# A change to a kernel

A Trainium2 kernel in raw Bass. Each change is traced through the code before it is run; then its result is given, and at the end why.

## The inputs

From the reference program:

~~~python
D_MODEL = 1024
BATCH = 1
SEQ = 512
DEPTH = 2
N_A_LAYERS = DEPTH // 2
N_B_LAYERS = DEPTH - N_A_LAYERS
CONV_WIDTH = 2 * D_MODEL
CONV_KERNEL = 31
N_HEADS = 16
QK_NOPE_DIM = 128
QK_ROPE_DIM = 64
V_HEAD_DIM = 128
KV_LORA_RANK = D_MODEL // 4
Q_LORA_RANK = D_MODEL // 2
ROPE_THETA = 10000.0
Q_BLOCK = 128
LN_EPS = 1e-5
RMS_EPS = 1e-6
MASK_VALUE = -1e30
kernel_name = "yoco_conformer_conv_mla_deepnorm"
_drawn_inputs = setup_inputs
def setup_inputs(seed: int = 0) -> dict:
    key = jax.random.key(seed)
    ks = jax.random.split(key, 20)
    f32 = jnp.float32
    beta = (8.0 * DEPTH) ** -0.25
    E = CONV_WIDTH
    HV = N_HEADS * V_HEAD_DIM
    def dense(k, shape, fan_in, scale=1.0):
        return jax.random.normal(k, shape, f32) * (scale * fan_in ** -0.5)
    def gain(k, shape):
        return 1.0 + 0.02 * jax.random.normal(k, shape, f32)
    def small(k, shape):
        return 0.02 * jax.random.normal(k, shape, f32)
    return {
        "x": jax.random.normal(ks[0], (BATCH, SEQ, D_MODEL), f32),
        "positions": jnp.broadcast_to(jnp.arange(SEQ, dtype=jnp.int32), (BATCH, SEQ)),
        "ln_g": gain(ks[1], (DEPTH, D_MODEL)),
        "ln_b": small(ks[2], (DEPTH, D_MODEL)),
        "a_w_in": dense(ks[3], (N_A_LAYERS, D_MODEL, 3 * E), D_MODEL),
        "a_b_in": small(ks[4], (N_A_LAYERS, 3 * E)),
        "a_conv_w": dense(ks[5], (N_A_LAYERS, CONV_KERNEL, E), CONV_KERNEL),
        "a_conv_b": small(ks[6], (N_A_LAYERS, E)),
        "a_norm_g": gain(ks[7], (N_A_LAYERS, E)),
        "a_norm_b": small(ks[8], (N_A_LAYERS, E)),
        "a_w_out": dense(ks[9], (N_A_LAYERS, E, D_MODEL), E, beta),
        "a_b_out": small(ks[10], (N_A_LAYERS, D_MODEL)),
        "kv_w_down": dense(ks[11], (D_MODEL, KV_LORA_RANK + QK_ROPE_DIM), D_MODEL),
        "kv_norm_g": gain(ks[12], (KV_LORA_RANK,)),
        "kv_w_uk": dense(ks[13], (KV_LORA_RANK, N_HEADS, QK_NOPE_DIM), KV_LORA_RANK),
        "kv_w_uv": dense(ks[14], (KV_LORA_RANK, N_HEADS, V_HEAD_DIM), KV_LORA_RANK),
        "b_w_in": dense(ks[15], (N_B_LAYERS, D_MODEL, Q_LORA_RANK + HV), D_MODEL),
        "b_q_norm_g": gain(ks[16], (N_B_LAYERS, Q_LORA_RANK)),
        "b_w_uq": dense(ks[17], (N_B_LAYERS, Q_LORA_RANK, N_HEADS, QK_NOPE_DIM + QK_ROPE_DIM), Q_LORA_RANK),
        "b_w_out": dense(ks[18], (N_B_LAYERS, HV, D_MODEL), HV, beta),
    }
def setup_inputs(seed=0):
    import zlib
    import numpy as np
    out = dict(_drawn_inputs(seed))
    spreads = {}
    factors = {'a_b_in': 8.0,
     'a_conv_b': 8.0,
     'a_norm_g': 8.0,
     'a_norm_b': 8.0,
     'a_b_out': 4.085,
     'kv_norm_g': 8.0,
     'b_q_norm_g': 8.0}
    for name, (base, spread) in spreads.items():
        noise = np.random.default_rng([zlib.crc32(name.encode()), seed]).standard_normal(out[name].shape)
        drawn = base * np.exp(spread * noise) if base else spread * noise
        out[name] = __import__('jax').numpy.asarray(drawn.astype(out[name].dtype))
    for name, factor in factors.items():
        out[name] = (out[name] * factor).astype(out[name].dtype)
    return out
~~~

## The kernel

This version passes the check below. Parts that the changes do not touch are left out, as marked.

~~~python
from contextlib import ExitStack
import numpy as np
import concourse.bass as bass
from concourse import mybir
F32 = mybir.dt.float32
F32R = mybir.dt.float32r
I32 = mybir.dt.int32
ALU = mybir.AluOpType
ACT = mybir.ActivationFunctionType
P = 128
BANK = 512
DEPTH = 2
D_MODEL = 1024
SEQ = 512
CONV_WIDTH = 2 * D_MODEL
TAPS = 31
PAD = TAPS - 1
N_HEADS = 16
NOPE = 128
ROPE = 64
V_DIM = 128
KV_RANK = D_MODEL // 4
Q_RANK = D_MODEL // 2
ALPHA = (2.0 * DEPTH) ** 0.25
# ... lines 25 to 30 left out
KD = D_MODEL // P
CT = CONV_WIDTH // P
RT = SEQ // P
KQ = Q_RANK // P
KV = KV_RANK // P
PAIRS = N_HEADS // 2
# ... lines 37 to 42 stand in the diff
LAT0 = OUT0 + CT
LATENTS = KV + 1 + KQ
ROPE_CHUNK = LAT0 + KV
BZ0 = LAT0 + LATENTS
FIN0 = BZ0 + N_HEADS
RAW_SLOTS = 2
SLOTS = 4
RESIDENT = SLOTS
UV = 0
QR = UV + KV * 2 * V_DIM
UK = QR + KQ * 2 * ROPE
QN = UK + KV * 2 * NOPE
BUNDLE = QN + KQ * 2 * NOPE
BUNDLE_PARTS = ((UV, UK), (UK, BUNDLE))
# ... lines 57 to 61 left out
V_QG = V_KVG + KV
V_ALL = V_QG + KQ
# ... lines 64 to 69 left out
def wait(eng, semaphore, value):
    if not isinstance(value, int) or value > 0:
        eng.wait_ge(semaphore, value)
def trunk_kernel(nc, x, positions, ln_g, ln_b, a_w_in, a_b_in, a_conv_w, a_conv_b, a_norm_g,
# ... lines 74 to 78 left out
    w_out_a = a_w_out.rearrange("a (k p) n -> (a k) p n", p=P)
    w_down = kv_w_down.rearrange("(k p) n -> p k n", p=P)
    w_in_b = b_w_in.rearrange("a (k p) n -> p (a k) n", p=P)
    w_out_b = b_w_out.rearrange("a (k p) n -> (a k) p n", p=P)
# ... lines 83 to 85 left out
    with ExitStack() as ctx:
# ... lines 87 to 94 left out
        def at(name, base, offset_words, shape, dtype=F32):
            return nc.alloc_sbuf_tensor_at(name, shape, dtype, offset=base + 4 * offset_words)
# ... lines 97 to 101 left out
        TILE = SEQ
        reg_x = region(8 * TILE)
        reg_xt = region(16 * TILE)
        reg_u = region(CT * (SEQ + PAD))
        reg_acc = region(CT * TILE)
        reg_z = region(CT * TILE)
# ... lines 108 to 119 left out
        bn = own("bn", [P, RT, HALVES, 6])
# ... lines 121 to 130 left out
        w_raw = [at(f"w_raw{i}", reg_w, i * CHUNK, [P, CHUNK]) for i in range(RAW_SLOTS)]
        w_hi = [at(f"w_hi{i}", reg_w, (RAW_SLOTS + i) * CHUNK, [P, CHUNK], F32R) for i in range(SLOTS)]
        w_lo = [at(f"w_lo{i}", reg_w, (RAW_SLOTS + SLOTS + i) * CHUNK, [P, CHUNK], F32R)
# ... lines 134 to 162 left out
        res = at("res", reg_xt, 0, [P, RT, D_MODEL])
        ln_rows = at("ln_rows", reg_xt, 8 * TILE, [P, 3, D_MODEL])
        ln_rows_b = at("ln_rows_b", reg_x, 0, [P, 2, D_MODEL])
# ... lines 166 to 184 left out
        gate = at("gate", reg_z, 0, [P, N_HEADS, SEQ])
# ... lines 186 to 191 left out
        qr_lo = at("qr_lo", reg_u, 15 * TILE, [P, SEQ], F32R)
        qr_stack = [[at(f"qr_stack{i}_{e}", reg_e, (2 * i + e) * TILE, [P, SEQ], F32R) for e in range(2)]
                    for i in range(2)]
        head_rows = (slice(0, ROPE), slice(ROPE, 2 * ROPE))
        bundle_raw = at("bundle_raw", reg_xt, 8 * TILE, [P, BUNDLE])
        prob_at = [0, 1, 3, 6]
        def bundle_tiles(name, slot, places):
            return [at(f"{name}{slot}_{n}", base, offset, [P, hi - lo], F32R)
                    for n, ((base, offset), (lo, hi)) in enumerate(zip(places, BUNDLE_PARTS))]
# ... lines 201 to 207 left out
        def piece(parts, lo, hi):
            n = 0 if hi <= UK else 1
            return parts[n][:, lo - BUNDLE_PARTS[n][0]:hi - BUNDLE_PARTS[n][0]]
        score_order = (3, 2, 1, 0)
        score_bank = (0, 3, 1, 0)
        turn_groups = ((3, ((3, 0),), 1), (1, ((1, 0),), 3), (2, ((2, 0), (0, 3 * P)), 4))
# ... lines 214 to 221 stand in the diff
        w_landed = [sem(f"w_landed{i}") for i in range(RAW_SLOTS)]
        w_hi_ready, w_lo_ready, w_used = sem("w_hi_ready"), sem("w_lo_ready"), sem("w_used")
        ident_ready, consts_ready = sem("ident_ready"), sem("consts_ready")
        vec_turned, taps_turned, vec_ready = sem("vec_turned"), sem("taps_turned"), sem("vec_ready")
        taps_hi_ready, taps_lo_ready, taps_ready = sem("taps_hi_ready"), sem("taps_lo_ready"), sem("taps_ready")
        x_turned, xt_hi_ready, xt_lo_ready = sem("x_turned"), sem("xt_hi_ready"), sem("xt_lo_ready")
        table_step, angles_ready, rope_ready = sem("table_step"), sem("angles_ready"), sem("rope_ready")
        evacuated = sem("evacuated")
# ... lines 230 to 238 left out
        var_ready, rstd_cols_ready, rstd_diag_ready, rstd_spread, rstd_ready, stat_step = (
            sem("var_ready"), sem("rstd_cols_ready"), sem("rstd_diag_ready"), sem("rstd_spread"), sem("rstd_ready"),
            sem("stat_step"))
        scaled, silu_done, gated, g_hi_ready, g_lo_ready = (
            sem("scaled"), sem("silu_done"), sem("gated"), sem("g_hi_ready"), sem("g_lo_ready"))
        res_landed, res_scaled, res_ready = sem("res_landed"), sem("res_scaled"), sem("res_ready")
        y_done, y_step, var_row_ready, rstd_row_ready, rstd_step, row_ready = (
            sem("y_done"), sem("y_step"), sem("var_row_ready"), sem("rstd_row_ready"),
# ... lines 247 to 260 left out
        scores_done, masked, neg_top_ready, exp_done, inv_ready, prob_ready = (
            sem("scores_done"), sem("masked"), sem("neg_top_ready"), sem("exp_done"),
            sem("inv_ready"), sem("prob_ready"))
        prob_turned, pt_hi_ready, pt_lo_ready, pv_done, gate_ready = (
            sem("prob_turned"), sem("pt_hi_ready"), sem("pt_lo_ready"), sem("pv_done"), sem("gate_ready"))
# ... lines 266 to 268 left out
        SHARED_TILE = 2
# ... lines 270 to 272 left out
        PROJ_BANK = (7, 5, 6, 7, 5, 5, 6)
# ... lines 274 to 288 left out
        def _(sp):
            def raw_free(c):
                wait(sp, w_hi_ready, c - RAW_SLOTS + 1)
                wait(sp, w_lo_ready, c - RAW_SLOTS + 1)
            def load_columns(slot, source, column):
                sp.dma_start(w_raw[slot][:].rearrange("p (k m) -> p k m", m=P),
                             source[:, :, bass.ds(column, P)]).then_inc(w_landed[slot], 16)
            def load_value_gate(j, first=0):
                for s in range(first, ROUND):
                    for w in range(2):
                        raw_free(2 * ROUND * j + 2 * s + w)
# ... lines 300 to 306 left out
            for row, vector, n in ((V_BIN, a_b_in, 3 * CT), (V_CONVB, a_conv_b, CT),
                                   (V_NG, a_norm_g, CT), (V_NB, a_norm_b, CT), (V_QG, b_q_norm_g, KQ)):
                sp.dma_start(vec_raw[row:row + n, :], vector.rearrange("a (n p) -> (a n) p", p=P)
                             ).then_inc(small_landed, 16)
            sp.dma_start(vec_raw[V_KVG:V_KVG + KV, :], kv_norm_g.rearrange("(n p) -> n p", p=P)
                         ).then_inc(small_landed, 16)
            sp.dma_start(freq[:], rope_freq).then_inc(small_landed, 16)
            sp.dma_start(pos_int[:], positions.broadcast_to([P, SEQ])).then_inc(small_landed, 16)
            load_value_gate(0, 1)
            with sp.Fori(1, ROUNDS) as j:
                load_value_gate(j)
            with sp.Fori(0, ROUNDS) as j:
# ... lines 319 to 336 stand in the diff
                if n < KV:
                    load_columns(c % 2, w_down, n * P)
                elif n == KV:
                    halves = w_raw[c % 2][:].rearrange("p (k b m) -> p b k m", b=2, m=ROPE)
                    for b in range(2):
                        sp.dma_start(halves[:, b], w_down[:, :, KV_RANK:KV_RANK + ROPE]
                                     ).then_inc(w_landed[c % 2], 16)
                else:
                    load_columns(c % 2, w_in_b, (n - KV - 1) * P)
            for i in range(ROUND):
                raw_free(BZ0 + i)
                load_columns((BZ0 + i) % 2, w_in_b, Q_RANK + i * P)
            sp.wait_ge(evacuated, OUT0 + KV + 1)
            for b in range(4):
                sp.dma_start(k_swap[32 * b:32 * b + 32, :], lat[32 * (b ^ 1):32 * (b ^ 1) + 32, KV, :]
                             ).then_inc(k_swapped, 16)
            with sp.Fori(1, ROUNDS - 1) as j:
                for s in range(ROUND):
                    raw_free(BZ0 + ROUND * j + s)
                    load_columns((BZ0 + s) % 2, w_in_b, Q_RANK + (ROUND * j + s) * P)
            def load_bundle(p):
                wait(sp, bundle_hi_ready, 2 * p)
                wait(sp, bundle_lo_ready, 2 * p)
                for off, source in ((UK, w_uk), (UV, w_uv)):
                    sp.dma_start(bundle_raw[:, off:off + KV * 2 * NOPE].rearrange("p (k m) -> p k m", k=KV),
                                 source[:, :, bass.ds(p * 2 * NOPE, 2 * NOPE)]).then_inc(bundle_landed, 16)
# ... lines 363 to 374 left out
            for i in range(N_HEADS - ROUND, N_HEADS):
                if i == N_HEADS - 2:
                    sp.wait_ge(lat_scaled, LATENTS)
                    load_bundle(0)
                raw_free(BZ0 + i)
# ... lines 380 to 388 left out
            with sp.Fori(0, PAIRS // 2 - 1) as i:
                for e in range(1, 3):
                    load_bundle(2 * i + e + 1)
                    swap_rotary(2 * i + e)
                    move_rotary_lo(2 * i + e, e % 2)
# ... lines 394 to 404 stand in the diff
                    sp.dma_start(ln_rows_b[:, 1, :], ln_b[1:2, :].broadcast_to([P, D_MODEL])
                                 ).then_inc(ln_rows_landed, 16)
            for r in range(RT):
                for half in range(HALVES):
                    cols = slice(half * BANK, (half + 1) * BANK)
                    sp.wait_ge(row_ready, HALVES * (RT + r) + half + 1)
                    sp.dma_start(out_rows[:, r, cols], res[:, r, cols]).then_inc(stored, 16)
            sp.wait_ge(stored, 16 * RT * HALVES)
        @block.gpsimd
        def _(pool):
# ... lines 415 to 426 left out
            def split_lo(c, raw, slot):
                pool.wait_ge(w_hi_ready, c + 1)
                wait(pool, w_used, c - SLOTS + 1)
                nc.gpsimd.tensor_tensor(w_lo[slot][:], w_raw[raw][:], w_hi[slot][:].bitcast(F32),
                                        ALU.subtract).then_inc(w_lo_ready, 1)
            def glu(t, slot):
                pool.wait_ge(evacuated, 2 * t + 2)
                nc.gpsimd.tensor_tensor(u[:, bass.ds(t, 1), PAD:].rearrange("p o n -> p (o n)"), val[slot][:], sig[slot][:],
                                        ALU.mult).then_inc(u_ready, 1)
# ... lines 436 to 454 left out
            def conv_matrices(j, part):
                pool.wait_ge(w_used, 2 * ROUND * j - 1)
                lo, hi = (0, TAPS // 2) if part == 0 else (TAPS // 2, TAPS)
                n = hi - lo
                taps = conv_w_hi[:, bass.ds(j * (ROUND * TAPS) - TAPS + lo, n)].bitcast(F32)
                nc.gpsimd.tensor_tensor(diag_hi[:, lo:hi, :],
                                        ident[:].unsqueeze(1).broadcast_to([P, n, P]),
                                        taps.unsqueeze(2).broadcast_to([P, n, P]),
                                        ALU.mult).then_inc(diag_hi_ready, 1)
            def conv_input_lo(j):
                pool.wait_ge(cu_hi_ready, j)
                nc.gpsimd.tensor_tensor(cu_lo[:], u[:, bass.ds(ROUND * j - 1, 1), :].rearrange("p o n -> p (o n)"),
                                        cu_hi[:].bitcast(F32), ALU.subtract).then_inc(cu_lo_ready, 1)
# ... lines 468 to 506 left out
            def turned_lo(q):
                r, half = q // 2, q % 2
                cut = (slice(None), slice(4 * half, 4 * half + 4), slice(r * P, (r + 1) * P))
                pool.wait_ge(ht_hi_ready, q + 1)
                pool.wait_ge(ht_copied, q + 1)
                nc.gpsimd.tensor_tensor(ht_lo[cut], ht_copy[:, q, :].rearrange("p (k n) -> p k n", k=4),
                                        ht_hi[cut].bitcast(F32), ALU.subtract).then_inc(ht_lo_pool, 1)
            def split_bundle_lo(p, slot, part):
                lo, hi = BUNDLE_PARTS[part]
# ... lines 516 to 555 left out
        def _(act):
# ... lines 557 to 585 left out
            def tap_times_u(k, slot):
# ... lines 587 to 589 left out
                nc.scalar.activation(tap_product[slot][:], u[:, SHARED_TILE, bass.ds(k, SEQ)],
                                     ACT.Identity if bias else ACT.Copy,
                                     scale=conv_w[:, bass.ds(k + SHARED_TILE * TAPS, 1)], **bias).then_inc(product_ready, 1)
            def conv_matrices(j, part):
                if part == 0:
                    act.wait_ge(w_used, 2 * ROUND * j - 1)
                for k in range(*((0, TAPS // 2) if part == 0 else (TAPS // 2, TAPS))):
                    nc.scalar.activation(
                        diag_lo[:, k, :], ident[:], ACT.Copy,
                        scale=conv_w_lo[:, bass.ds(j * (ROUND * TAPS) - TAPS + k, 1)].bitcast(F32)
# ... lines 600 to 709 left out
            def split_bundle_hi(p, slot, part):
                lo, hi = BUNDLE_PARTS[part]
# ... lines 712 to 715 left out
            def keep_rotary(p):
                act.wait_ge(proj_done, 7 * p + 1)
                wait(act, qr_lo_ready, 32 * p)
                nc.scalar.activation(qr_raw[:], bank[PROJ_BANK[0]][:], ACT.Copy).then_inc(qr_kept, 1)
            def rotary_hi(p, slot):
                act.wait_ge(qr_rotated, p + 1)
                for e in range(2):
                    rows = head_rows[e]
# ... lines 724 to 771 left out
            def transposed_hi(h):
                for g, (from_bank, group, _) in enumerate(turn_groups):
                    act.wait_ge(prob_turned, 3 * h + g + 1)
                    for b, first in group:
                        nc.scalar.activation(pt_hi[:, 0:b + 1, b * P:(b + 1) * P],
                                             bank[from_bank][:, first:first + (b + 1) * P].rearrange(
                                                 "p (k n) -> p k n", k=b + 1), ACT.Copy).then_inc(pt_hi_ready, 1)
            act.wait_ge(w_used, FIN0)
# ... lines 780 to 788 left out
            def head(g, s):
# ... lines 790 to 800 left out
                else:
                    keep_head(2 * g + s // 2, 1)
                    p = 2 * g + s // 2 + 1
                    if not isinstance(p, int) or p < PAIRS:
                        keep_rotary(p)
                        keep_values(p, (s // 2 + 1) % 2)
# ... lines 807 to 818 stand in the diff
            nc.vector.memset(vsum[:], 0.0).then_inc(sums_cleared, 1)
            for q in range(2 * RT):
                r, half = q // 2, q % 2
                dve.wait_ge(xt_hi_ready, q + 1)
                cut = (slice(None), slice(4 * half, 4 * half + 4), slice(r * P, (r + 1) * P))
                nc.vector.tensor_tensor(xt_lo[cut], bank[q % 4][:].rearrange("p (k n) -> p k n", k=4),
                                        xt_hi[cut].bitcast(F32), ALU.subtract).then_inc(xt_lo_ready, 1)
# ... lines 826 to 832 left out
            chained(nc.vector.tensor_scalar(angle[:], pos[:], freq[:, 0:1], None, ALU.mult))
            chained(nc.vector.tensor_scalar(turns[:], angle[:], 1.0 / TWO_PI, ROUNDER, ALU.mult, ALU.add))
            chained(nc.vector.tensor_scalar(turns[:], turns[:], -ROUNDER, None, ALU.add))
            for part in (PI_A, PI_B, PI_C):
                chained(nc.vector.scalar_tensor_tensor(out=angle[:], in0=turns[:], scalar=-part, in1=angle[:],
                                                       op0=ALU.mult, op1=ALU.add))
            chained(nc.vector.tensor_scalar(angle_c[:], angle[:], 0.5 * np.pi, None, ALU.add))
            chained(nc.vector.tensor_scalar(turns[:], angle_c[:], PI_SAFE, -TWO_PI, ALU.is_gt, ALU.mult))
            chained(nc.vector.tensor_tensor(angle_c[:], angle_c[:], turns[:], ALU.add))
            chained(nc.vector.tensor_scalar(angle_c[:], angle_c[:], PI_SAFE, -PI_SAFE, ALU.min, ALU.max))
            chained(nc.vector.tensor_scalar(angle[:], angle[:], PI_SAFE, -PI_SAFE, ALU.min, ALU.max))
            nc.vector.tensor_scalar(angle[:], angle[:], freq[:, 1:2], None, ALU.mult).then_inc(angles_ready, 1)
            dve.wait_ge(taps_hi_ready, 1)
            nc.vector.tensor_copy(conv_w[:], bank[4][:, 0:CT * TAPS]).then_inc(taps_ready, 1)
            nc.vector.tensor_tensor(conv_w_lo[:], bank[4][:, 0:CT * TAPS], conv_w_hi[:].bitcast(F32),
                                    ALU.subtract).then_inc(taps_lo_ready, 1)
            DVE_TILES = ROUND - 1
            def convolve(first, starts, done):
                taken, last_of, pos = [0] * len(starts), [0] * len(starts), 0
                while min(taken) < TAPS:
                    for i, begin in enumerate(starts):
# ... lines 854 to 859 left out
                        if k == 0:
                            dve.wait_ge(u_ready, t + 1)
                            nc.vector.tensor_scalar(acc_t, shifted, tap, vec[:, bass.ds(V_CONVB + t, 1)],
                                                    ALU.mult, ALU.add).then_inc(tap_done, 1)
                        else:
                            dve.wait_ge(tap_done, done + last_of[i])
                            nc.vector.scalar_tensor_tensor(out=acc_t, in0=shifted, scalar=tap, in1=acc_t,
                                                           op0=ALU.mult, op1=ALU.add).then_inc(tap_done, 1)
# ... lines 868 to 870 left out
            def add_to_csum(t, n):
                wait(dve, csum_done, n)
                nc.vector.tensor_tensor(csum[:], csum[:], acc[:, bass.ds(t, 1), :].rearrange("p o n -> p (o n)"),
                                        ALU.add).then_inc(csum_done, 1)
# ... lines 875 to 897 left out
            for t in range(CT + 2):
# ... lines 899 to 902 left out
                if t >= 2 and t % 2 == 0:
                    dve.wait_ge(squared, t - 1)
                    wait(dve, vsum_done, t // 2 - 1)
                    nc.vector.tensor_tensor(vsum[:], vsum[:], sq[(t - 2) % 4][:], ALU.add).then_inc(vsum_done, 1)
# ... lines 907 to 911 left out
            def refined_rstd(var, std, t, rstd, ready):
                stat(nc.vector.reciprocal(rstd, std))
                stat(nc.vector.tensor_tensor(t, rstd, rstd, ALU.mult))
                stat(nc.vector.tensor_tensor(t, t, var, ALU.mult))
                stat(nc.vector.tensor_scalar(t, t, -0.5, 1.5, ALU.mult, ALU.add))
                nc.vector.tensor_tensor(rstd, rstd, t, ALU.mult).then_inc(ready, 1)
            dve.wait_ge(var_done, 1)
            nc.vector.tensor_scalar(var_cols[:], bank[7][:, 0:RT], 1.0 / CONV_WIDTH, LN_EPS, ALU.mult, ALU.add
                                    ).then_inc(var_ready, 1)
            dve.wait_ge(rstd_cols_ready, 1)
            for b in range(RT):
                nc.vector.tensor_scalar(rstd_diag[:, b * P:(b + 1) * P], ident[:], rstd_cols[:, b:b + 1], None,
                                        ALU.mult).then_inc(rstd_diag_ready, 1)
            dve.wait_ge(rstd_ready, 1)
            dve.wait_ge(centered, CT)
            def gate_branch(t):
                dve.wait_ge(silu_done, t + 1)
                dve.wait_ge(evacuated, Z0 + t + 1)
                nc.vector.tensor_tensor(acc[:, t, :], acc[:, t, :], z_a[:, t, :], ALU.mult).then_inc(gated, 1)
            def branch_lo(t):
                dve.wait_ge(g_hi_ready, t + 1)
                nc.vector.tensor_tensor(g_lo[:, t, :], acc[:, t, :], g_hi[:, t, :].bitcast(F32), ALU.subtract
                                        ).then_inc(g_lo_ready, 1)
            for t in range(CT + 6):
                if t < CT:
                    nc.vector.tensor_tensor(acc[:, t, :], acc[:, t, :], rstd_a[:], ALU.mult).then_inc(scaled, 1)
                if 3 <= t < CT + 3:
# ... lines 939 to 957 stand in the diff
                    nc.vector.scalar_tensor_tensor(out=halves[half], in0=halves[half], scalar=mean_var[:, r, 0:1],
                                                   in1=rows[:, 0, cols[half]], op0=ALU.subtract, op1=ALU.mult
# ... lines 960 to 966 stand in the diff
            dve.wait_ge(res_ready, RT)
            def turned_lo(r):
                for q in (2 * r, 2 * r + 1):
                    cut = (slice(None), slice(4 * (q % 2), 4 * (q % 2) + 4), slice(r * P, (r + 1) * P))
                    dve.wait_ge(ht_hi_ready, q + 1)
# ... lines 972 to 978 stand in the diff
                instruction.then_inc(b_step, 1)
                bcount[0] += 1
                dve.wait_ge(b_step, bcount[0])
            dve.wait_ge(row_ready, 2 * RT)
            for which, tiles in ((0, range(KV)), (1, range(KV + 1, LATENTS))):
                for m in tiles:
                    dve.wait_ge(evacuated, OUT0 + m + 1)
                    if m == tiles[0]:
                        b_next(nc.vector.tensor_tensor(b_sum[:, which, :], lat[:, m, :], lat[:, m, :], ALU.mult))
                    else:
                        b_next(nc.vector.tensor_tensor(b_sq[:], lat[:, m, :], lat[:, m, :], ALU.mult))
                        b_next(nc.vector.tensor_tensor(b_sum[:, which, :], b_sum[:, which, :], b_sq[:], ALU.add))
            dve.wait_ge(k_swapped, 64)
            dve.wait_ge(rope_ready, 2)
            b_next(nc.vector.tensor_tensor(lat[:, KV, :], lat[:, KV, :], cos[:], ALU.mult))
            b_next(nc.vector.tensor_tensor(k_swap[:], k_swap[:], sin[:], ALU.mult))
            for which, rank in ((0, KV_RANK), (1, Q_RANK)):
                dve.wait_ge(b_sum_done, which + 1)
                nc.vector.tensor_scalar(b_var[:, which, :], bank[4 + which][:], 1.0 / rank, RMS_EPS,
                                        ALU.mult, ALU.add).then_inc(b_var_ready, 1)
            dve.wait_ge(b_std_ready, 1)
            dve.wait_ge(b_var_ready, 2)
            for which in range(2):
                refined_rstd(b_var[:, which, :], b_std[:, which, :], b_newton[:], b_rstd[:, which, :], b_rstd_ready)
                dve.wait_ge(b_rstd_ready, which + 1)
            for m in range(LATENTS):
                if m == KV:
                    nc.vector.tensor_tensor(lat[:, KV, :], lat[:, KV, :], k_swap[:], ALU.add).then_inc(lat_scaled, 1)
# ... lines 1007 to 1011 left out
            for m in range(LATENTS):
                dve.wait_ge(lat_hi_ready, m + 1)
                hi, lo = ((ckv_hi[:, m, :], ckv_lo[:, m, :]) if m < KV else (kr_hi[:], kr_lo[:]) if m == KV
                          else (cq_hi[:, m - KV - 1, :], cq_lo[:, m - KV - 1, :]))
                nc.vector.tensor_tensor(lo, lat[:, m, :], hi.bitcast(F32), ALU.subtract).then_inc(lat_lo_ready, 1)
            def mask_scores(h):
                for i, b in enumerate(score_order):
                    n = (b + 1) * P
                    dve.wait_ge(scores_done, RT * h + i + 1)
# ... lines 1021 to 1038 left out
            def rotary_lo(p, slot):
                for e in range(2):
                    rows = head_rows[e]
                    dve.wait_ge(qr_hi_ready, 2 * p + e + 1)
                    nc.vector.tensor_tensor(qr_lo[rows, :], qr_raw[rows, :], qr_stack[slot][e][rows, :].bitcast(F32),
                                            ALU.subtract).then_inc(qr_split, 1)
            def pair_lo(p, slot):
                for half in range(2):
                    dve.wait_ge(proj_hi_ready, 6 * p + half + 1)
                    cut = (slice(None), slice(2 * half, 2 * half + 2), slice(None))
                    nc.vector.tensor_tensor(v_lo[slot][cut], bank[PROJ_BANK[1 + half]][:].rearrange("p (t n) -> p t n", t=2),
                                            v_hi[slot][cut].bitcast(F32), ALU.subtract).then_inc(proj_lo_ready, 1)
            def head_lo(p, e):
                for n, (hi, lo) in enumerate(((k_hi, k_lo), (q_hi, q_lo))):
                    dve.wait_ge(proj_hi_ready, 6 * p + 2 + 2 * e + n + 1)
                    nc.vector.tensor_tensor(lo[e][:], bank[PROJ_BANK[3 + 2 * e + n]][:], hi[e][:].bitcast(F32),
                                            ALU.subtract).then_inc(proj_lo_ready, 1)
            def transposed_lo(h):
                n = 0
                for from_bank, group, _ in turn_groups:
                    n += len(group)
                    dve.wait_ge(pt_hi_ready, RT * h + n)
                    for b, first in group:
                        cut = (slice(None), slice(0, b + 1), slice(b * P, (b + 1) * P))
# ... lines 1063 to 1065 left out
            def gate_head(h):
                dve.wait_ge(pv_done, h + 1)
                tile = gate[:, bass.ds(h, 1), :].rearrange("p o n -> p (o n)")
                nc.vector.tensor_tensor(tile, bank[4][:], tile, ALU.mult).then_inc(gate_ready, 1)
            dve.wait_ge(consts_ready, 4)
            rotary_lo(0, 0)
            dve.wait_ge(w_used, FIN0)
# ... lines 1073 to 1094 left out
                    if not isinstance(p, int) or p < PAIRS:
                        pair_lo(p, (s // 2 + 1) % 2)
                transposed_lo(h)
            dve.wait_ge(evacuated, OUT0 + LATENTS + N_HEADS)
            heads_loop(dve, head)
            for k in range(CT):
# ... lines 1101 to 1111 stand in the diff
                last = None
                for n, (s_hi, s_lo, m_hi, m_lo) in enumerate(parts):
                    for m, (a, b) in enumerate(((s_lo, m_hi), (s_hi, m_lo), (s_hi, m_hi))):
                        last = nc.tensor.matmul(out_ap, a, b, start=(start and n == 0 and m == 0),
                                                stop=(stop and n == len(parts) - 1 and m == 2))
                return last
            pe.wait_ge(ident_ready, 2)
            for r in range(RT):
                pe.wait_ge(x_landed[r], 16)
                for half in range(2):
                    q = 2 * r + half
                    wait(pe, xt_lo_ready, q - 3)
                    for k in range(4):
                        last = nc.tensor.transpose(bank[q % 4][:, k * P:(k + 1) * P],
                                                   x_in[:, r, (4 * half + k) * P:(4 * half + k + 1) * P], ident[:])
                    last.then_inc(x_turned, 1)
            def small_transposes():
                pe.wait_ge(small_landed, 16 * SMALL_DMAS)
                for t in range(CT):
                    last = nc.tensor.transpose(bank[4][:, t * TAPS:(t + 1) * TAPS],
                                               taps_raw[:, t * P:(t + 1) * P], ident[0:TAPS, 0:TAPS])
                last.then_inc(taps_turned, 1)
                nc.tensor.transpose(bank[5][:, 0:V_ALL], vec_raw[:], ident[0:V_ALL, 0:V_ALL]
                                    ).then_inc(vec_turned, 1)
            def columns(c, slot, out_bank, bank_free, hi, lo):
                pe.wait_ge(w_hi_ready, c + 1)
                pe.wait_ge(w_lo_ready, c + 1)
                wait(pe, evacuated, bank_free)
                parts = [(w_hi[slot][:, k * P:(k + 1) * P], w_lo[slot][:, k * P:(k + 1) * P],
                          hi[:, k, :], lo[:, k, :]) for k in range(KD)]
                product(bank[out_bank][:], parts, True, True).then_inc(w_used, 1)
# ... lines 1143 to 1151 left out
            def convolve(j):
# ... lines 1153 to 1155 left out
                pe.wait_ge(evacuated, 2 * ROUND * j)
                parts = [(diag_hi[:, k, :], diag_lo[:, k, :], cu_hi[:, k:k + SEQ], cu_lo[:, k:k + SEQ])
                         for k in range(TAPS)]
                product(bank[6][:], parts, True, True).then_inc(pe_conv_done, 1)
# ... lines 1160 to 1163 left out
            for i in range(CT):
# ... lines 1165 to 1168 left out
                if i == VAR_AT:
                    pe.wait_ge(vsum_done, CT // 2)
                    pe.wait_ge(vsum_odd_done, CT // 2)
                    for b in range(RT):
                        for n, part in enumerate((vsum, vsum_odd)):
                            last = nc.tensor.matmul(bank[7][:, b:b + 1], part[:, b * P:(b + 1) * P], ones[:, 0:1],
                                                    start=n == 0, stop=n == 1)
                    last.then_inc(var_done, 1)
                if i == VAR_AT + 1:
                    pe.wait_ge(rstd_diag_ready, RT)
# ... lines 1179 to 1220 stand in the diff
                for k in range(4):
                    last = nc.tensor.transpose(bank[q][:, k * P:(k + 1) * P],
                                               res[:, r, (4 * half + k) * P:(4 * half + k + 1) * P], ident[:])
                    if q == 2 * (RT - 2) and k == 0:
                        last.then_inc(w_used, 1)
                last.then_inc(h_turned, 1)
            def turn_early(r, half):
                if (r, half) == (RT - 2, HALVES - 1):
                    turn_h(0)
                    turn_h(1)
                if (r, half) == (RT - 1, 0):
# ... lines 1232 to 1238 stand in the diff
            most, rest = slice(0, (RT - 1) * P), slice((RT - 1) * P, SEQ)
            def latent(n, cut):
                c = LAT0 + n
                pe.wait_ge(w_hi_ready, c + 1)
                pe.wait_ge(w_lo_ready, c + 1)
                parts = [(w_hi[c % SLOTS][:, k * P:(k + 1) * P], w_lo[c % SLOTS][:, k * P:(k + 1) * P],
                          ht_hi[:, k, cut], ht_lo[:, k, cut]) for k in range(KD)]
                return product(bank[n][:, cut], parts, True, True)
# ... lines 1247 to 1253 left out
            for n in range(2):
                latent(n, rest).then_inc(w_used, 1)
            for n in range(2, LATENTS):
                c = LAT0 + n
                columns(c, c % SLOTS, n % 4, OUT0 + n - 3 if n >= 4 else 0, ht_hi, ht_lo)
            def gate_round(j):
                for s in range(ROUND):
                    c = BZ0 + ROUND * j + s
                    columns(c, (BZ0 + s) % SLOTS, (LATENTS + s) % 4,
                            OUT0 + LATENTS + ROUND * j + s - 3, ht_hi, ht_lo)
            gate_round(0)
            for which in range(2):
                pe.wait_ge(b_step, SQUARE_STEPS[which])
# ... lines 1267 to 1270 left out
            def project_pair(p, slot):
                bh, bl = bundle_hi[slot], bundle_lo[slot]
                pe.wait_ge(bundle_lo_ready, 2 * p + 1)
                wait(pe, proj_lo_ready, 6 * p - 3)
                cols = [(QR + k * 2 * ROPE, QR + (k + 1) * 2 * ROPE) for k in range(KQ)]
                product(bank[PROJ_BANK[0]][:], [(piece(bh, *cols[k]), piece(bl, *cols[k]), cq_hi[:, k, :], cq_lo[:, k, :])
                                                for k in range(KQ)], True, True).then_inc(proj_done, 1)
                cols = [(UV + k * 2 * V_DIM, UV + (k + 1) * 2 * V_DIM) for k in range(KV)]
                for half in range(2):
                    wait(pe, proj_lo_ready, 6 * p - 1 + half)
                    for t in range(2):
                        cut = slice((2 * half + t) * P, (2 * half + t + 1) * P)
                        last = product(bank[PROJ_BANK[1 + half]][:, t * 2 * V_DIM:(t + 1) * 2 * V_DIM],
                                       [(ckv_hi[:, k, cut], ckv_lo[:, k, cut], piece(bh, *cols[k]), piece(bl, *cols[k]))
                                        for k in range(KV)], True, True)
                    last.then_inc(proj_done, 1)
            def project_head(p, e, slot):
# ... lines 1288 to 1293 left out
                cols = [(UK + k * 2 * NOPE + e * NOPE, UK + k * 2 * NOPE + (e + 1) * NOPE) for k in range(KV)]
# ... lines 1295 to 1298 left out
                cols = [(QN + k * 2 * NOPE + e * NOPE, QN + k * 2 * NOPE + (e + 1) * NOPE) for k in range(KQ)]
# ... lines 1300 to 1302 left out
            def scores(h, p, e, slot):
                pe.wait_ge(proj_lo_ready, 6 * p + 4 + 2 * e)
                half, stack = head_rows[e], qr_stack[slot][e]
                for i, b in enumerate(score_order):
                    n = (b + 1) * P
                    cut = slice(b * P, n)
                    if i in (0, 3):
                        wait(pe, masked, RT * h + (0, None, None, 1)[i])
                    else:
                        wait(pe, pt_lo_ready, RT * (h - 1) + i)
# ... lines 1313 to 1317 left out
                    nc.tensor.matmul(bank[score_bank[i]][:, 0:n], stack[:, cut], kr_hi[:, 0:n], start=False, stop=True
                                     ).then_inc(scores_done, 1)
            def turn(h):
                for to_bank, group, normalised in turn_groups:
                    pe.wait_ge(prob_ready, RT * h + normalised)
                    for b, first in group:
                        for k in range(b + 1):
                            last = nc.tensor.transpose(bank[to_bank][:, first + k * P:first + (k + 1) * P],
                                                       prob[:, (prob_at[b] + k) * P:(prob_at[b] + k + 1) * P],
                                                       ident[:])
                    last.then_inc(prob_turned, 1)
            def attend(h, e, slot):
                pe.wait_ge(pt_lo_ready, RT * (h + 1))
                wait(pe, gate_ready, h)
                cols = slice(e * V_DIM, (e + 1) * V_DIM)
                for k in range(RT):
                    last = product(bank[4][:, k * P:], [(v_hi[slot][:, k, cols], v_lo[slot][:, k, cols],
                                                        pt_hi[:, k, k * P:], pt_lo[:, k, k * P:])],
                                   k == 0, k == RT - 1)
                last.then_inc(pv_done, 1)
# ... lines 1338 to 1343 left out
            pe.wait_ge(evacuated, OUT0 + LATENTS + N_HEADS)
# ... lines 1345 to 1347 left out
            def head(g, s):
# ... lines 1349 to 1356 left out
                    attend(h - 1, (s - 1) % 2, ((s - 1) // 2) % 2)
                    project_head(2 * g + s // 2, 1, (s // 2) % 2)
                    p = 2 * g + s // 2 + 1
                    if not isinstance(p, int) or p < PAIRS:
                        project_pair(p, (s // 2 + 1) % 2)
# ... lines 1362 to 1369 stand in the diff
def kernel(**inputs):
    import numpy as _np
    import concourse.bacc as _bacc
    from concourse import mybir as _mybir
    from concourse.bass_utils import run_bass_kernel_spmd as _run
# ... lines 1375 to 1386 left out
~~~

## The check

Each version is built for the chip and then run in the instruction-level simulator with its race detector on. The run must end, and the outputs must be finite and agree with the reference within bounds. A version can fail by a data race, a semaphore race, a deadlock, NaN or inf, wrong values, a read of memory that it has not written, or a refusal by the build. The simulator fills memory that was never written with NaN and refuses most reads of bytes that still belong to an earlier tile. The race detector takes semaphore waits and drains, with what follows from them, as order. Queue order serves between TensorE's matmuls and transposes, except in the row-tile case below; on another engine it does not order a compute instruction's write after an earlier compute instruction's read, whatever the distance. It also counts as data races, when nothing orders them, two engines on one PSUM bank and 32-partition quadrant, reads included; two matmuls from different row tiles of one tiling mode into one bank and quadrant; and two Pool instructions in which different Q7 cores both read or both write the same 16 partitions, the cores being counted from each operand's start partition. A wait on an engine's compute instruction covers its earlier compute instructions. Most reads of SBUF or PSUM bytes last written under another tensor's name are refused, padding included.

## Change 1, to the kernel above

~~~diff
--- before.py
+++ after.py
@@ -37,6 +37,7 @@
 HALVES = D_MODEL // BANK
 ROUND = 4
 ROUNDS = CT // ROUND
+PASS = CT // HALVES
 CHUNK = KD * P
 Z0 = 2 * CT
 OUT0 = Z0 + CT
@@ -214,8 +215,8 @@
         prob = at("prob", reg_xt, 8 * TILE + BUNDLE, [P, 10 * P])
         pt_hi = at("pt_hi", reg_x, 0, [P, RT, SEQ], F32R)
         pt_lo = at("pt_lo", reg_x, 4 * TILE, [P, RT, SEQ], F32R)
-        fg_hi = [at(f"fg_hi{i}", reg_u, i * TILE, [P, SEQ], F32R) for i in range(4)]
-        fg_lo = [at(f"fg_lo{i}", reg_u, (4 + i) * TILE, [P, SEQ], F32R) for i in range(4)]
+        fg_hi = at("fg_hi", reg_u, 0, [P, N_HEADS, SEQ], F32R)
+        fg_lo = at("fg_lo", reg_z, 0, [P, N_HEADS, SEQ], F32R)
         bank = [ctx.enter_context(nc.psum_tensor(f"bank{i}", [P, BANK], F32)) for i in range(8)]
         x_landed = [sem(f"x_landed{r}") for r in range(RT)]
         small_landed = sem("small_landed")
@@ -319,18 +320,21 @@
                 for s in range(ROUND):
                     raw_free(Z0 + ROUND * j + s)
                     load_columns(s % 2, w_in_a, 2 * CONV_WIDTH + (ROUND * j + s) * P)
-            def load_output_a(k):
-                raw_free(OUT0 + k)
-                sp.dma_start(w_raw[k % 2][:], w_out_a[k]).then_inc(w_landed[k % 2], 16)
-            for k in range(SLOTS):
-                load_output_a(k)
+            def load_output(c0, n, source):
+                raw_free(c0 + n)
+                half, k = n // PASS, 2 * (n % PASS)
+                sp.dma_start(w_raw[n % 2][:].rearrange("p (k m) -> p k m", k=2),
+                             source[k:k + 2, :, half * BANK:(half + 1) * BANK].rearrange("k p m -> p k m")
+                             ).then_inc(w_landed[n % 2], 16)
+            for n in range(SLOTS):
+                load_output(OUT0, n, w_out_a)
             sp.wait_ge(w_used, OUT0)
             sp.dma_start(res[:], x_rows).then_inc(res_landed, 16)
             sp.dma_start(ln_rows[:, 0, :], ln_g[0:1, :].broadcast_to([P, D_MODEL])).then_inc(res_landed, 16)
             sp.dma_start(ln_rows[:, 1, :], ln_b[0:1, :].broadcast_to([P, D_MODEL])).then_inc(res_landed, 16)
             sp.dma_start(ln_rows[:, 2, :], a_b_out.broadcast_to([P, D_MODEL])).then_inc(res_landed, 16)
-            for k in range(SLOTS, CT):
-                load_output_a(k)
+            for n in range(SLOTS, CT):
+                load_output(OUT0, n, w_out_a)
             for n in range(LATENTS):
                 c = LAT0 + n
                 raw_free(c)
@@ -394,11 +398,9 @@
             swap_rotary(PAIRS - 1)
             move_rotary_lo(PAIRS - 1, (PAIRS - 1) % 2)
             sp.wait_ge(proj_done, 7 * (PAIRS - 1))
-            for k in range(CT):
-                c = FIN0 + k
-                raw_free(c)
-                sp.dma_start(w_raw[c % 2][:], w_out_b[k]).then_inc(w_landed[c % 2], 16)
-                if k == 1:
+            for n in range(CT):
+                load_output(FIN0, n, w_out_b)
+                if n == 1:
                     sp.wait_ge(pv_done, N_HEADS)
                     sp.dma_start(ln_rows_b[:, 0, :], ln_g[1:2, :].broadcast_to([P, D_MODEL])
                                  ).then_inc(ln_rows_landed, 16)
@@ -807,12 +809,14 @@
                     transposed_hi(h)
             heads_loop(act, head)
             act.wait_ge(proj_done, 7 * PAIRS)
-            for k in range(CT):
-                c = FIN0 + k
+            for n in range(CT):
+                c = FIN0 + n
                 split_hi(c, c % 2, c % SLOTS, landed_value(c))
-                act.wait_ge(gate_ready, k + 1)
-                wait(act, w_used, c - SLOTS + 1)
-                nc.scalar.activation(fg_hi[k % 4][:], gate[:, k, :], ACT.Copy).then_inc(g_hi_ready, 1)
+                for k in range(2 * n, min(2 * n + 2, CT)):
+                    act.wait_ge(gate_ready, k + 1)
+                    if k >= KQ + KQ + KV + KV:
+                        act.wait_ge(scores_done, RT * N_HEADS)
+                    nc.scalar.activation(fg_hi[:, k, :], gate[:, k, :], ACT.Copy).then_inc(g_hi_ready, 1)
         @block.vector
         def _(dve):
             nc.vector.memset(csum[:], 0.0).then_inc(sums_cleared, 1)
@@ -939,19 +943,26 @@
                     gate_branch(t - 3)
                 if t >= 6:
                     branch_lo(t - 6)
-            def row_norm(n, r, rows, scale, meanwhile=None):
+            HALF_STEPS, ROW_STEPS = 2, 4
+            PROJECTION_STEPS = RT * (HALF_STEPS + ROW_STEPS)
+            def keep_half(which, r, half, scale):
+                before = PROJECTION_STEPS * which + (HALF_STEPS * r if half == 0 else HALF_STEPS * RT + ROW_STEPS * r)
+                rows_half = res[:, r, half * BANK:(half + 1) * BANK]
+                dve.wait_ge(y_done, HALVES * RT * which + RT * half + r + 1)
+                nc.vector.scalar_tensor_tensor(out=rows_half, in0=rows_half, scalar=scale,
+                                               in1=bank[RT * half + r][:], op0=ALU.mult, op1=ALU.add
+                                               ).then_inc(y_step, 1)
+                dve.wait_ge(y_step, before + 1)
+                nc.vector.bn_stats(bn[:, r, half, :], rows_half).then_inc(y_step, 1)
+            def row_norm(which, r, rows, scale, meanwhile=None):
+                n = RT * which + r
+                before = PROJECTION_STEPS * which + HALF_STEPS * RT + ROW_STEPS * r
                 halves = [res[:, r, half * BANK:(half + 1) * BANK] for half in range(HALVES)]
                 cols = [slice(half * BANK, (half + 1) * BANK) for half in range(HALVES)]
-                for half in range(HALVES):
-                    dve.wait_ge(y_done, HALVES * n + half + 1)
-                    nc.vector.scalar_tensor_tensor(out=halves[half], in0=halves[half], scalar=scale,
-                                                   in1=bank[2 * r + half][:], op0=ALU.mult, op1=ALU.add
-                                                   ).then_inc(y_step, 1)
-                    dve.wait_ge(y_step, 6 * n + 2 * half + 1)
-                    nc.vector.bn_stats(bn[:, r, half, :], halves[half]).then_inc(y_step, 1)
+                keep_half(which, r, 1, scale)
                 if meanwhile:
                     meanwhile()
-                dve.wait_ge(y_step, 6 * n + 4)
+                dve.wait_ge(y_step, before + 2)
                 nc.vector.bn_aggr(mean_var[:, r, :], bn[:, r].rearrange("p a b -> p (a b)")).then_inc(var_row_ready, 1)
                 dve.wait_ge(var_row_ready, n + 1)
                 for half in range(HALVES):
@@ -960,7 +971,7 @@
                                                    ).then_inc(y_step, 1)
                 dve.wait_ge(rstd_row_ready, n + 1)
                 for half in range(HALVES):
-                    dve.wait_ge(y_step, 6 * n + 5 + half)
+                    dve.wait_ge(y_step, before + 3 + half)
                     nc.vector.scalar_tensor_tensor(out=halves[half], in0=halves[half], scalar=rstd_row[:, r, 1:2],
                                                    in1=rows[:, 1, cols[half]], op0=ALU.mult, op1=ALU.add
                                                    ).then_inc(row_ready, 1)
@@ -972,7 +983,9 @@
                     nc.vector.tensor_tensor(ht_lo[cut], bank[q][:].rearrange("p (k n) -> p k n", k=4),
                                             ht_hi[cut].bitcast(F32), ALU.subtract).then_inc(ht_lo_ready, 1)
             for r in range(RT):
-                row_norm(r, r, ln_rows, 1.0, (lambda: turned_lo(RT - 2)) if r == RT - 1 else None)
+                keep_half(0, r, 0, 1.0)
+            for r in range(RT):
+                row_norm(0, r, ln_rows, 1.0, (lambda: turned_lo(RT - 2)) if r == RT - 1 else None)
             turned_lo(RT - 1)
             bcount = [0]
             def b_next(instruction):
@@ -1101,11 +1114,13 @@
                 if k == 2:
                     gate_head(N_HEADS - 1)
                 dve.wait_ge(g_hi_ready, CT + k + 1)
-                nc.vector.tensor_tensor(fg_lo[k % 4][:], gate[:, k, :], fg_hi[k % 4][:].bitcast(F32), ALU.subtract
+                nc.vector.tensor_tensor(fg_lo[:, k, :], gate[:, k, :], fg_hi[:, k, :].bitcast(F32), ALU.subtract
                                         ).then_inc(g_lo_ready, 1)
+            for r in range(RT):
+                keep_half(1, r, 0, ALPHA)
             dve.wait_ge(ln_rows_landed, 32)
             for r in range(RT):
-                row_norm(RT + r, r, ln_rows_b, ALPHA)
+                row_norm(1, r, ln_rows_b, ALPHA)
         @block.tensor
         def _(pe):
             def product(out_ap, parts, start, stop):
@@ -1179,42 +1194,43 @@
                     nc.tensor.matmul(bank[7][:], ones[:], rstd_diag[:], start=True, stop=True).then_inc(rstd_spread, 1)
                 columns(Z0 + i, i % SLOTS, i % 4, Z0 + i - 3, xt_hi, xt_lo)
             def output_projection(c0, hi, lo, ring, banks_free, after=None):
-                def tile(k, r, half):
-                    c = c0 + k
+                def tile(n, k, r):
+                    slot, half = (c0 + n) % SLOTS, n // PASS
                     cut = slice(r * P, (r + 1) * P)
-                    cols = slice(half * BANK, (half + 1) * BANK)
-                    return product(bank[2 * r + half][:],
-                                   [(hi(k)[:, cut], lo(k)[:, cut], w_hi[c % SLOTS][:, cols], w_lo[c % SLOTS][:, cols])],
+                    cols = slice(k % 2 * BANK, (k % 2 + 1) * BANK)
+                    return product(bank[RT * half + r][:],
+                                   [(hi(k)[:, cut], lo(k)[:, cut], w_hi[slot][:, cols], w_lo[slot][:, cols])],
                                    k == 0, k == CT - 1)
-                def arrive(k):
-                    pe.wait_ge(w_hi_ready, c0 + k + 1)
-                    pe.wait_ge(w_lo_ready, c0 + k + 1)
-                    pe.wait_ge(g_lo_ready, ring * CT + k + 1)
-                for k in range(CT - RESIDENT):
-                    arrive(k)
-                    for r in range(RT):
-                        if k == 0 and r in banks_free:
-                            pe.wait_ge(*banks_free[r])
-                        for half in range(HALVES):
-                            last = tile(k, r, half)
-                    last.then_inc(w_used, 1)
+                def arrive(n):
+                    pe.wait_ge(w_hi_ready, c0 + n + 1)
+                    pe.wait_ge(w_lo_ready, c0 + n + 1)
+                for n in range(CT - RESIDENT):
+                    arrive(n)
+                    for k in (2 * (n % PASS), 2 * (n % PASS) + 1):
+                        if n < PASS:
+                            pe.wait_ge(g_lo_ready, ring * CT + k + 1)
+                        for r in range(RT):
+                            if k == 0 and RT * (n // PASS) + r in banks_free:
+                                pe.wait_ge(*banks_free[RT * (n // PASS) + r])
+                            last = tile(n, k, r)
+                            if n == PASS - 1 and k == CT - 1:
+                                last.then_inc(y_done, 1)
+                            if n == PASS and k == r == 0:
+                                last.then_inc(w_used, 1)
+                    if n != PASS - 1:
+                        last.then_inc(w_used, 1)
                 for r in range(RT):
-                    early = CT - 1 if r == 0 else CT - RESIDENT
-                    for half in range(HALVES):
-                        for k in range(CT - RESIDENT, early):
-                            if half == 0:
-                                arrive(k)
-                            tile(k, r, half)
-                    for half in range(HALVES):
-                        for k in range(early, CT):
-                            if r == half == 0:
-                                arrive(k)
-                            last = tile(k, r, half)
-                            if r == RT - 1 and half == HALVES - 1 and k < CT - 1:
-                                last.then_inc(w_used, 1)
-                        last.then_inc(y_done, 1)
-                        if after:
-                            after(r, half)
+                    for n in range(CT - RESIDENT, CT):
+                        if r == 0:
+                            arrive(n)
+                        for k in (2 * (n % PASS), 2 * (n % PASS) + 1):
+                            last = tile(n, k, r)
+                        if r == RT - 1 and n < CT - 1:
+                            last.then_inc(w_used, 1)
+                        if n == CT - 1:
+                            last.then_inc(y_done, 1)
+                        if after and (n - (CT - RESIDENT)) % 2 == 1:
+                            after(r, (n - (CT - RESIDENT)) // 2)
             def turn_h(q):
                 r, half = q // 2, q % 2
                 pe.wait_ge(row_ready, 2 * r + 2)
@@ -1232,7 +1248,7 @@
                     turn_h(2)
                     turn_h(3)
             output_projection(OUT0, lambda k: g_hi[:, k, :], lambda k: g_lo[:, k, :], 0,
-                              {0: (evacuated, OUT0 - 2), 1: (evacuated, OUT0), 3: (rstd_ready, 1)},
+                              {r: (evacuated, OUT0 - RT + 1 + r) for r in range(RT)} | {2 * RT - 1: (rstd_ready, 1)},
                               turn_early)
             turn_h(4)
             turn_h(5)
@@ -1362,8 +1378,8 @@
                 turn(h)
             heads_loop(pe, head)
             attend(N_HEADS - 1, (N_HEADS - 1) % 2, ((N_HEADS - 1) // 2) % 2)
-            output_projection(FIN0, lambda k: fg_hi[k % 4], lambda k: fg_lo[k % 4], 1,
-                              {2: (gate_ready, N_HEADS)})
+            output_projection(FIN0, lambda k: fg_hi[:, k, :], lambda k: fg_lo[:, k, :], 1,
+                              {RT: (gate_ready, N_HEADS)})
 INPUTS = ["x", "positions", "ln_g", "ln_b", "a_w_in", "a_b_in", "a_conv_w", "a_conv_b", "a_norm_g",
           "a_norm_b", "a_w_out", "a_b_out", "kv_w_down", "kv_norm_g", "kv_w_uk", "kv_w_uv", "b_w_in",
           "b_q_norm_g", "b_w_uq", "b_w_out"]
~~~

### Trace

1. Hunks in order.
- `PASS = CT // HALVES` = 8.
- `fg_hi` becomes one tensor at `reg_u` 0, and `fg_lo` one at `reg_z` 0. Both are [128,16,512].
- SP: `load_output(c0, n, source)` replaces both weight loaders. It touches `w_raw[n % 2]` and `w_landed[n % 2]`.
- ACT: the final loop writes up to two `fg_hi` tiles per chunk. A `scores_done` wait is added and a `w_used` wait removed.
- DVE: `keep_half` and `row_norm` renumber `y_step`, `y_done` and the banks. The final subtract is in place over `gate`.
- PE: `output_projection` runs by column halves, writing bank `RT*half + r`. The `banks_free` keys become bank numbers.

2. Constants: CT=16, KD=8, KV=2, KQ=4, LATENTS=7. Hence Z0=32, OUT0=48, LAT0=64, BZ0=71, FIN0=87. FIN0 is odd, which matters for slot parity.

3. `fg_hi` and `fg_lo` space. `fg_hi` takes 8192 words of `reg_u`, which has 16·542=8672. `fg_lo` has exactly the extent of `gate`.
Is the in-place subtract legal? `in0=gate[:, k, :]` and out `fg_lo[:, k, :]` are the same bytes element for element, and two SBUF sources exclude the 2-port modes. ACT's read of `gate[:, k, :]` precedes it through `dve.wait_ge(g_hi_ready, CT + k + 1)`. `gate_head(15)` touches only tile 15, at k==2, before tile 15 is converted. No later read uses the name `gate` on a converted tile.

4. What lived in `reg_u`? `qr_lo` is at tile 15; the other names are in lines left out. ACT first does `act.wait_ge(proj_done, 7 * PAIRS)`, which ends the projection reads. From k=12 it waits `scores_done` 64, after the last scores. With the placements unseen, nothing printed contradicts this.

5. First projection, `w_used`. For n=0..6, one increment each gives 7. n=7 has none at its end, but the first product of n=8 supplies the 8th. n=8..11 end at 12, n=12..14 in the r=3 pass reach 15, and `turn_h(4)` gives the 16th. The constant LAT0=64 is met.

6. `y_done`: at n=7, k=15 the four rows give 1..4 (banks 0..3); at n=15 rows r give 5..8 (banks 4..7). `keep_half` waits `8*which + 4*half + r + 1`, which agrees.
`y_step`: half 0 uses 2 per row, total 8; each row then uses 4, from `before = 8 + 4r`. `before + 1` is the sum, `+2` the statistics, `+3` and `+4` the two gain steps. The total is 24 = `PROJECTION_STEPS`.

7. Banks for the first projection. Z tiles 12..15 sit in banks 0..3, and `OUT0 - RT + 1 + r` = 45..48 is exactly their evacuation. Bank 7 waits `rstd_ready`. Banks 4..6 are entered at n=8, after all 16 `g_lo_ready` counts, hence after DVE passed `rstd_ready` and `centered`.
`turn_h(0..3)` reuses banks 0..3, whose half-0 sums DVE read before any `row_ready`. `turn_h(4..7)` reuses banks 4..7 after row r's own second half is read: `row_ready` 6 covers rows 0..2, banks 4..6, and 8 covers bank 7.

8. First projection loads. `c = 48 + n`, so c%2 = n%2. `raw_free(c)` waits for both splits of chunk c-2, which occupied the same slot. Shape: two 512-column rows into a [P,1024] slot; the matmul's `k % 2` selects the same half. Correct.

9. Second projection loads. SP calls `load_output(FIN0, n, w_out_b)`, which writes `w_raw[n % 2]` and increments `w_landed[n % 2]`. ACT still runs `split_hi(c, c % 2, c % SLOTS, landed_value(c))` with c = 87+n. The removed SP code used `w_raw[c % 2]` and `w_landed[c % 2]`. Do they agree?
- n=0: SP writes slot 0; ACT's chunk 87 uses slot 1.
- n=1: SP writes slot 1; ACT's chunk 88 uses slot 0.
They disagree for every n. The body of `split_hi` is left out, but its raw-slot argument is printed as `c % 2`.

10. Does it hang? n=0 passes `raw_free(87)` (counts 86). n=1 passes `raw_free(88)` (counts 87, chunk 86 split). Neither needs a new split. Chunk 87 then finds slot 1 filled by n=1. Each slot still gets eight loads, so the counts can be met; the first pairs do not hang.

11. The n=2 load. It waits `raw_free(89)`: `w_hi_ready` and `w_lo_ready` at least 88, so chunk 87 is split. It then writes `w_raw[0]`. That slot holds n=0, which chunk 88 reads in ACT's split and in Pool's `split_lo`. Those reads raise the counts to 89, which SP has not waited for.
The other SP wait in between is `sp.wait_ge(pv_done, N_HEADS)` at n==1. It concerns PE attention and does not cover chunk 88: PE waits for weights only after attending.
So the DMA's write of slot 0 is unordered with ACT's and Pool's reads of it.

12. Is n=0's own DMA at least ordered before n=2's? SP never waits `w_landed[0]`, and the splits it waited for (chunk 87) waited on slot 1. The Trainium skill's DMA page says DMAs through the same engine or queue are not ordered except by the completion semaphore. So no wait on `w_landed[0]` orders the two DMA writes of `w_raw[0]`; whether the wait for n=1's full count on slot 1, a later DMA of the same queue, covers n=0's write is left open here.

13. Values too: chunk 87 carries n=1's weights (rows k=2,3) while PE multiplies them with `fg` tiles 0 and 1. The product would be wrong even with lucky timing.

14. Remaining: final banks. `attend(15)` waited for all `pt_lo_ready`, so banks 0..3 are drained. Bank 4 waits `gate_ready` 16, and banks 5..7 follow the last `proj_lo_ready` wait in `scores`. These hold.

15. Weighing. The odd FIN0 breaks the slot parity of every final weight chunk. The first consequence is the unordered rewrite of `w_raw[0]` by the n=2 load, against chunk 88's reads. It exists on every schedule and its write precedes its own semaphore increment. The wrong values rank behind. The forecast is a data race.

Verdict before the run: it fails with a data race (chance of passing: 3 in 100).

### Result

The version failed with a data race.

~~~text
RaceCondition: Single-core race (core 0)
WRITE(w_raw0_70) without proper synchronization with prior op READ(w_raw0_70) which is Activation instruction #593, but this WRITE is only synchronized with Activation instructions through #590. The current op is SDMA packets on HWDGE queue of SP (qSPDynamicHW) engines 0,1,2,3,4,5,6,7,8,9,10,11,12,13,14,15 (#209 on engine 0).
Prior Instruction I-2702 : ACT Activation wait:S[w_used]>=85 out=[dt.float32r@w_hi0_72_set:[[1024, 128], [1, 1024]]] in=[dt.float32@w_raw0_70_set:[[1024, 128], [1, 1024]], 0, 1, 0] func=ActivationFunctionType.Copy  update:S[w_hi_ready]++1
Current Instruction I-661 :  SP DMACopy wait:S[w_lo_ready]>=88 out=[dt.float32@w_raw0_70_set:[[1024, 128], [512, 2], [1, 512]]] in=[dt.float32@in_b_w_out_dram_set+524288:[[1024, 128], [131072, 2], [1, 512]]] queue=qSPDynamicHW mode=Copy oob_is_err=True cce_op=AluOpType.bypass single_packet=False ant_dge_precooked=True  update:S[w_landed0]+=16
~~~

## Trying a fix

Step 11 found it: the SP DMA, waiting for `w_lo_ready` 88 at source offset 524288 (4·131072, so n=2), rewrites `w_raw0` against ACT's split, whose own wait is `w_used` 85 (chunk 88). `load_output` must use parity `(c0 + n) % 2` for buffer and semaphore.

~~~diff
--- before.py
+++ after.py
@@ -324,7 +324,7 @@
                 raw_free(c0 + n)
                 half, k = n // PASS, 2 * (n % PASS)
-                sp.dma_start(w_raw[n % 2][:].rearrange("p (k m) -> p k m", k=2),
+                sp.dma_start(w_raw[(c0 + n) % 2][:].rearrange("p (k m) -> p k m", k=2),
                              source[k:k + 2, :, half * BANK:(half + 1) * BANK].rearrange("k p m -> p k m")
-                             ).then_inc(w_landed[n % 2], 16)
+                             ).then_inc(w_landed[(c0 + n) % 2], 16)
             for n in range(SLOTS):
                 load_output(OUT0, n, w_out_a)
~~~

With base 87 the load of chunk c fills the slot and raises the semaphore that ACT and Pool use for c, and `raw_free(c)` covers both reads of chunk c-2. Base 48 is even, so the first projection is unchanged. No count or space moves. The remaining risk is a second fault behind this one, most likely the larger `fg_hi` over left-out tensors in `reg_u`; the printed guards for it look deliberate, so a pass is likely. Chance of passing: 86 in 100.

The patched version passed the check.

The pass confirms that the two changed indices clear the reported race and that no second fault shows in the simulator; the patched version was not run on a chip. The patch cures the fault and gives up no overlap and no part of the change. One correction: the forecast says the load "raises the semaphore that ACT and Pool use for c", but the printed `split_lo` waits `w_hi_ready` and `w_used`, so Pool follows the load through ACT's split.

## Why change 1 failed

The rule comes from the message and the code: a slot's rewrite must wait for its reader, and `raw_free` counts only through the chunk two earlier. For these loads that is enough only when the load and the splits pick the same slot for each chunk. Before the change the final loader did so, with `w_raw[c % 2]` and `w_landed[c % 2]`.

A chip would be harmed (not run). The load can overwrite weights during the read, and by the code chunk 87 takes n=1's rows 2 and 3 whatever the timing.

The trace in hindsight. Steps 9 and 11 decided it, and both hold.

The recount agrees on FIN0 = 87, 16 `w_used` increments in the first projection, 24 `y_step` counts per projection and evacuation waits 45..48.

Step 9 left the body of `split_hi` open; the message settles its raw slot. Step 4 rests on left-out placements in `reg_u`. The patched version, which changes only the slot index, supports it in the simulator.

The wrong weights (step 13) are not separately shown by a run. By the code the patched version does not have them.

To carry over. When two loaders of one slot ring, one indexing it by a relative number and the other by the absolute chunk number, are merged into one helper with a relative index, compute each caller's base modulo the ring size and compare writer and reader slots; here one base was even and the other odd.
